# A change to a kernel

A Trainium2 kernel in Tile. Each change is traced through the code before it is run; then its result is given, and at the end why.

## The inputs

From the reference program:

~~~python
D_MODEL = 1024
BATCH = 1
SEQ = 1024
DEPTH = 1
N_MEM = 256
A_HEADS = 4
A_HEAD_DIM = 64
A_V_DIM = 2 * A_HEAD_DIM
B_GROUPS = ((128, 1), (512, 4), (2048, 16))
B_HEADS_PER_GROUP = 4
B_HEAD_DIM = 128
C_HEADS = 4
C_HEAD_DIM = 128
N_BRANCHES = 3
BRANCH_WIDTH = 512
D_FF = -(-8 * D_MODEL // (3 * 256)) * 256
Q_BLOCK = 128
EPS = 1e-6
ALIBI_MAX_BIAS = 8.0
A_QK_COLS = A_HEADS * 2 * A_HEAD_DIM
A_V_COLS = A_HEADS * A_V_DIM
B_COLS = len(B_GROUPS) * B_HEADS_PER_GROUP * B_HEAD_DIM
C_Q_COLS = C_HEADS * C_HEAD_DIM
IN_SIZES = (A_QK_COLS, A_QK_COLS, A_V_COLS, B_COLS, B_COLS, B_COLS, C_Q_COLS)
D_IN = sum(IN_SIZES)
DEPTH_2 = 2
MEM_LEN = 256
HEAD_DIM = 64
N_MIX_HEADS = D_MODEL // HEAD_DIM
N_MEM_HEADS = 4
N_TOK_HEADS = N_MIX_HEADS - N_MEM_HEADS
TOK_WIDTH = N_TOK_HEADS * HEAD_DIM
MEM_WIDTH = N_MEM_HEADS * HEAD_DIM
MIX_WIDTH = TOK_WIDTH + MEM_WIDTH
Q_LORA = 384
KV_LORA = 256
QK_NOPE = 64
QK_ROPE = 32
V_DIM = HEAD_DIM
QK_DIM = QK_NOPE + QK_ROPE
CONV_W = 4
def setup_inputs(seed=0):
    out = dict(first_inputs(seed))
    for name, value in second_inputs(seed + 1).items():
        if name != "x":
            out[name + "_2"] = value
    return out
def setup_inputs(seed=0):
    import zlib
    import numpy as np
    out = dict(_drawn_inputs(seed))
    spreads = {}
    factors = {'norm_mix': 3.367,
     'b_gate': 8.0,
     'a_q_norm': 5.952,
     'a_k_norm': 6.366,
     'a_lambda_k1': 8.0,
     'a_lambda_q2': 8.0,
     'a_subln': 6.578,
     'b_q_norm': 8.0,
     'b_k_norm': 8.0,
     'mem_norm': 8.0,
     'c_q_norm': 8.0,
     'c_k_norm': 8.0,
     'norm_ffn': 3.95,
     'mem_2': 3.108,
     'mla_q_norm_2': 8.0,
     'mla_w_uq_2': 2.713,
     'mla_kv_norm_2': 8.0,
     'lru_conv_b_2': 6.271,
     'lru_b_rgate_2': 64.0,
     'lru_b_igate_2': 64.0,
     'w_mem_kv_2': 2.995,
     'ln_g_2': 3.972,
     'ln_b_2': 3.506}
    for name, (base, spread) in spreads.items():
        noise = np.random.default_rng([zlib.crc32(name.encode()), seed]).standard_normal(out[name].shape)
        drawn = base * np.exp(spread * noise) if base else spread * noise
        out[name] = __import__('jax').numpy.asarray(drawn.astype(out[name].dtype))
    for name, factor in factors.items():
        out[name] = (out[name] * factor).astype(out[name].dtype)
    return out
~~~

## The kernel

This version passes the check below. Parts that the changes do not touch are left out, as marked.

~~~python
import math
from contextlib import ExitStack, contextmanager
from itertools import chain, islice
import concourse.bass as bass
import concourse.tile as tile
from concourse import mybir
from concourse.masks import make_identity
F32 = mybir.dt.float32
F32R = mybir.dt.float32r
F16 = mybir.dt.float16
I32 = mybir.dt.int32
AF = mybir.ActivationFunctionType
ALU = mybir.AluOpType
AX = mybir.AxisListType
PSUM = bass.MemoryType.PSUM
DRAM = bass.MemoryType.DRAM
P = 128
T = 1024
D = 1024
NTB = T // P
DFF = 2816
EPS = 1e-6
ALPHA = 4.0 ** 0.25
LAMBDA_INIT = 0.8 - 0.6 * math.exp(-0.3 * 0)
SLOPES_A = [2.0 ** (-8.0 * i / 4) for i in range(1, 5)]
SLOPES_B = [2.0 ** (-8.0 * i / 12) for i in range(1, 13)]
DILATION = [1, 4, 16]
MASKED = -(2.0 ** 100)
INV_FREQ = [
    float.fromhex(s)
    for s in (
        "0x1.0000000000000p+0", "0x1.1feb340000000p-1", "0x1.43d1360000000p-2", "0x1.6c310e0000000p-3",
        "0x1.99999a0000000p-4", "0x1.ccab860000000p-5", "0x1.030dc40000000p-5", "0x1.235a720000000p-6",
        "0x1.47ae140000000p-7", "0x1.7089380000000p-8", "0x1.9e7c6e0000000p-9", "0x1.d22a500000000p-10",
        "0x1.0624de0000000p-10", "0x1.26d42c0000000p-11", "0x1.4b96be0000000p-12", "0x1.74eea60000000p-13",
    )
]
def two_pi_parts(n, bits):
    from fractions import Fraction
    two_pi = Fraction(6283185307179586476925286766559005768394, 10 ** 39)
    parts = []
    for i in range(n):
        e = math.floor(math.log2(float(two_pi)))
        q = Fraction(2) ** (e - bits + 1)
        v = (two_pi // q) * q if i < n - 1 else Fraction(float(two_pi))
        parts.append(float(v))
        two_pi -= v
    return parts
def run(*generators):
    for _ in chain(*generators):
        pass
class Kernel:
    def __init__(self, tc, ins, out):
        self.tc, self.nc, self.I, self.out = tc, tc.nc, ins, out
        self.n, self.banks = 0, {}
    BASE = {"wr": 2, "wh": 4, "wl": 4, "st1": 10, "st2": 8, "st4": 8, "st8": 4, "st8i": 1, "st12": 2, "lw": 1}
    PHASES = [
        {"hl": 2, "oa": 1, "bb": 1, "bst": 2, "bcs": 2, "gt": 2},
        {"pe2": 2, "px2": 2},
        {"ct": 2, "hl": 7, "rp": 1, "kr": 2},
        {"e0": 5, "hl": 4, "mv": 2, "av2": 1, "av": 1},
        {"e": 2, "hl": 3, "av2": 1, "av": 1},
        {"u2": 4, "gb": 2, "hl": 1, "lhl": 1, "lt": 2, "bns": 2, "av": 1},
    ]
    MID = [
        {"pa": 9, "pe": 6, "px": 2, "nm": 2, "sq": 2, "ev": 3},
        {"pb": 8, "u": 4, "nm": 2, "ev": 2},
    ]
    BANKS = [
        {"mm": 3, "sc": 2, "tr": 2, "pv": 1},
        {},
        {},
        {"sc": 3, "tr": 2, "pv": 2},
        {"sc": 2, "tr": 2, "pv": 1},
        {"mm": 2, "lp": 1, "lg": 1, "sc": 1, "tr": 1, "pv": 1},
    ]
    @contextmanager
    def phase(self, i):
        with self.tc.tile_pool(name=f"p{i}", bufs=1, reuse_waits="tile") as self.work, self.psum(**self.BANKS[i]):
            self.pools = {
                tag: (pool, n)
                for pool, tags in ((self.base, self.BASE), (self.mid, self.MID[i > 1]), (self.work, self.PHASES[i]))
                for tag, n in tags.items()
            }
            yield
    @contextmanager
    def psum(self, **tags):
        outer = self.banks
        if not tags:
            yield
            return
        with self.tc.tile_pool(name=self.name("ps"), bufs=1, space=PSUM, reuse_waits="tile") as pool:
            self.banks = {**outer, **{tag: (pool, n) for tag, n in tags.items()}}
            for tag in tags:
                self.ps(tag)
            yield
        self.banks = outer
    def name(self, s):
        self.n += 1
        return f"{s}{self.n}"
    def sb(self, tag, shape, dtype=F32):
        pool, bufs = self.pools[tag]
        return pool.tile(list(shape), dtype, name=self.name(tag), tag=tag, bufs=bufs)
    def pa(self, shape=(P, 1024), dtype=F32):
        return self.sb("pa", shape, dtype)
    def pb(self, shape=(P, 1024), dtype=F32):
        return self.sb("pb", shape, dtype)
    def pe(self, shape=(P, 1024), dtype=F32):
        return self.sb("pe", shape, dtype)
    def px(self, shape=(P, 1024), dtype=F32):
        return self.sb("px", shape, dtype)
    def hl(self, heads=0, tag="hl"):
        if heads:
            t = self.sb("hl", (P, 1024), F32R)
            v = t[:, :heads * P].rearrange("p (h i e) -> p h i e", h=heads, i=2)
            return t, v[:, :, 0, :], v[:, :, 1, :]
        t = self.sb(tag, (P, 2, 512), F32R)
        return t, t[:, 0, :], t[:, 1, :]
    def ev(self, shape=(P, 512), dtype=F32):
        return self.sb("ev", shape, dtype)
    def tt(self, name, shape=(P, 8, 512)):
        return self.tp.tile(list(shape), F32R, name=self.name(name), tag="t", bufs=4)
    def th_operand(self, name):
        return [t[:, i:i + 4, :] for t in (self.tt(name), self.tt(name)) for i in (0, 4)]
    def st(self, n):
        return self.sb(f"st{n}", (P, n))
    def ps(self, tag, n=512):
        pool, bufs = self.banks[tag]
        return pool.tile([P, n], F32, name=self.name(tag), tag=tag, bufs=bufs)
    def scratch(self, shape, s="scr"):
        nm = self.name(s)
        return self.dram.tile(list(shape), F32, name=nm, tag=nm)
    def dma(self, out, in_):
        self.nc.sync.dma_start(out=out, in_=in_)
    def split(self, h, l, src, scale=None):
        nc = self.nc
        if scale is None:
            nc.scalar.copy(h, src)
            nc.vector.tensor_sub(l, src, h.bitcast(F32))
        else:
            nc.scalar.activation(out=h, in_=src, func=AF.Copy, scale=scale)
            nc.vector.scalar_tensor_tensor(
                out=l, in0=src, scalar=scale, in1=h.bitcast(F32), op0=ALU.mult, op1=ALU.subtract
            )
    def weights(self, parts, a, b, eng=None):
        n = a * b
        ts = [self.sb(tag, (P, 1024), dt) for tag, dt in (("wr", F32), ("wh", F32R), ("wl", F32R))]
        raw, hi, lo = [t[:, :n].rearrange("p (a b) -> p a b", a=a) for t in ts]
        for dst, src in parts:
            self.dma(dst(raw), src)
        self.nc.scalar.copy(ts[1][:, :n], ts[0][:, :n])
        (eng or self.weight_lo).tensor_tensor(
            out=ts[2][:, :n], in0=ts[0][:, :n], in1=ts[1][:, :n].bitcast(F32), op=ALU.subtract
        )
        return hi, lo
    def slab(self, w, c0, n=128):
        k = w.shape[0] // P
        h, l = self.weights([(lambda t: t, w.rearrange("(k p) m -> p k m", p=P)[:, :, c0:c0 + n])], k, n)
        return [(h[:, i, :], l[:, i, :]) for i in range(k)]
    def pieces(self, w, c0, n, eng=None, order=None):
        k = w.shape[0] // P
        out = {}
        for i in order or range(0, k, 2):
            m = min(2, k - i)
            src = w[i * P:(i + m) * P, c0:c0 + n].rearrange("(k p) m -> p k m", p=P)
            h, l = self.weights([(lambda t: t, src)], m, n, eng)
            out.update({i + j: (h[:, j, :], l[:, j, :]) for j in range(m)})
        return out
    def mm3(self, out, pairs):
        terms = [t for (ah, al), (bh, bl) in pairs for t in ((ah, bh), (ah, bl), (al, bh))]
        self.mmf(out, terms)
    def mmw(self, out, pairs, side, first):
        if not first:
            return self.mm3(out, pairs)
        head, tail = [], []
        for (ah, al), (bh, bl) in pairs:
            head += [(ah, bh), (al, bh) if side else (ah, bl)]
            tail.append((ah, bl) if side else (al, bh))
        self.mmf(out, head + tail)
    def mmf(self, out, pairs, stop=True):
        n = len(pairs)
        for i, (a, b) in enumerate(pairs):
            self.nc.tensor.matmul(out, lhsT=a, rhs=b, start=(i == 0), stop=(stop and i == n - 1))
    def rstd(self, ss, n, d):
        nc = self.nc
        r = self.st(n)
        nc.gpsimd.tensor_scalar(r, ss, 1.0 / d, EPS, op0=ALU.mult, op1=ALU.add)
        nc.gpsimd.tensor_tensor(out=r, in0=r, in1=self.neghalf.to_broadcast([P, n]), op=ALU.pow)
        return r
    def row_rstd(self, x, d):
        ss = self.st(2)
        for i in range(2):
            junk = self.sb("sq", (P, 512))
            self.nc.scalar.activation(
                out=junk[:, :d // 2], in_=x[:, i * d // 2:(i + 1) * d // 2], func=AF.Square, accum_out=ss[:, i:i + 1]
            )
        s1 = self.st(1)
        self.nc.gpsimd.tensor_tensor(out=s1, in0=ss[:, 0:1], in1=ss[:, 1:2], op=ALU.add)
        return self.rstd(s1, 1, d)
    def transpose4(self, srcs, rows=P):
        ps = self.ps("tr")
        for j, s in enumerate(srcs):
            self.nc.tensor.transpose(ps[:rows, j * P:(j + 1) * P], s, self.ident)
        return ps
    def to_fm(self, src, dst, tb):
        for half in range(2):
            ps = self.transpose4([src[:, (half * 4 + j) * P:(half * 4 + j + 1) * P] for j in range(4)])
            v = ps.rearrange("p (c t) -> p c t", c=4)
            h, l = dst(half, tb)
            self.split(h, l, v)
    def constants(self):
        nc, c, I = self.nc, self.cst, self.I
        self.ident = c.tile([P, P], F32, name="ident")
        make_identity(nc, self.ident)
        self.neghalf = c.tile([P, 1], F32, name="neghalf")
        nc.gpsimd.memset(self.neghalf, -0.5)
        self.neg1 = c.tile([P, 1], F32, name="neg1")
        nc.gpsimd.memset(self.neg1, -1.0)
        self.base_e = c.tile([P, 1], F32, name="base_e")
        nc.gpsimd.memset(self.base_e, math.e)
        self.ident_r = c.tile([P, P], F32R, name="ident_r")
        nc.vector.tensor_copy(self.ident_r, self.ident)
        m = self.ev((P, P))
        nc.gpsimd.memset(m, 0.0)
        nc.gpsimd.affine_select(
            out=m, in_=m, pattern=[[-1, P]], compare_op=ALU.is_ge, fill=MASKED, base=0, channel_multiplier=1
        )
        self.mask_r = c.tile([P, P], F32R, name="mask_r")
        nc.vector.tensor_copy(self.mask_r, m)
    def small_constants(self):
        nc, c, I = self.nc, self.cst, self.I
        lv = self.ev((P, 4, 64))
        for i, k in enumerate(("a_lambda_q1", "a_lambda_k1", "a_lambda_q2", "a_lambda_k2")):
            self.dma(lv[:, i, :], I[k][0:1, :].to_broadcast([P, 64]))
        prod = self.ev((P, 2, 64))
        for i in range(2):
            nc.vector.tensor_tensor(out=prod[:, i], in0=lv[:, 2 * i], in1=lv[:, 2 * i + 1], op=ALU.mult)
        dots = self.st(2)
        nc.vector.tensor_reduce(out=dots, in_=prod, axis=AX.X, op=ALU.add)
        ex = self.st(2)
        nc.gpsimd.tensor_tensor(out=ex, in0=self.base_e.to_broadcast([P, 2]), in1=dots, op=ALU.pow)
        self.neglam = c.tile([P, 1], F32, name="neglam")
        nc.vector.tensor_sub(self.neglam, ex[:, 1:2], ex[:, 0:1])
        nc.vector.tensor_scalar(self.neglam, self.neglam, LAMBDA_INIT, None, op0=ALU.subtract)
        g = c.tile([P, 6], F32, name="gains")
        for i, k in enumerate(("a_q_norm", "a_k_norm")):
            for j in range(2):
                self.dma(g[j * 64:j * 64 + 64, i:i + 1], I[k].rearrange("o d -> d o"))
        for i, k in enumerate(("b_q_norm", "b_k_norm", "c_q_norm", "c_k_norm")):
            self.dma(g[:, 2 + i:3 + i], I[k].rearrange("o d -> d o"))
        self.gk = c.tile([P, 3], F32, name="gk")
        for i, s in enumerate((-(64 ** -0.5), -(128 ** -0.5), 128 ** -0.5)):
            nc.vector.scalar_tensor_tensor(
                out=self.gk[:, i:i + 1], in0=g[:, 2 * i:2 * i + 1], scalar=s, in1=g[:, 2 * i + 1:2 * i + 2],
                op0=ALU.mult, op1=ALU.mult,
            )
        self.g_sub = c.tile([P, 1], F32, name="g_sub")
        self.dma(self.g_sub, I["a_subln"].rearrange("o d -> d o"))
        nc.vector.tensor_scalar(self.g_sub, self.g_sub, 1.0 - LAMBDA_INIT, None, op0=ALU.mult)
        self.hb_gate = c.tile([P, 24], F32, name="hb_gate")
        self.dma(self.hb_gate, I["b_gate"].rearrange("o (c p) -> p (o c)", p=P))
        nc.vector.tensor_scalar(self.hb_gate, self.hb_gate, 0.5, None, op0=ALU.mult)
        self.gains_mla = c.tile([P, 5], F32, name="gains_mla")
        self.dma(self.gains_mla[:, 0:3], I["mla_q_norm_2"].rearrange("o (c p) -> p (o c)", p=P))
        self.dma(self.gains_mla[:, 3:5], I["mla_kv_norm_2"].rearrange("o (c p) -> p (o c)", p=P))
    def rope_tables(self):
        nc, c = self.nc, self.cst
        self.cos = c.tile([P, NTB, 16], F32, name="cos")
        self.sin2 = c.tile([P, NTB, 2, 16], F32, name="sin2")
        pi_ = self.sb("st8i", (P, NTB), I32)
        self.dma(pi_, self.I["positions_2"].rearrange("o (b p) -> p (o b)", p=P))
        pf = self.st(8)
        nc.vector.tensor_copy(pf, pi_)
        ang = self.ev((P, NTB, 16))
        for j in range(16):
            nc.vector.tensor_scalar(ang[:, :, j], pf, INV_FREQ[j], None, op0=ALU.mult)
        k = self.ev((P, NTB, 16))
        magic = 1.5 * 2.0 ** 23
        nc.vector.tensor_scalar(k, ang, 1.0 / (2.0 * math.pi), magic, op0=ALU.mult, op1=ALU.add)
# ... lines 280 to 289 left out
    def head_norm(self, ps, nh, hd):
        nc = self.nc
        sq = self.sb("sq", (P, 512))
        nc.scalar.activation(out=sq, in_=ps, func=AF.Square)
        ss = self.st(nh)
        nc.vector.tensor_reduce(out=ss, in_=sq.rearrange("p (h d) -> p h d", h=nh), axis=AX.X, op=ALU.add)
        r = self.rstd(ss, nh, hd)
        out = self.sb("nm", (P, 512))
        nc.vector.tensor_tensor(
            out=out.rearrange("p (h d) -> p h d", h=nh), in0=ps.rearrange("p (h d) -> p h d", h=nh),
# ... lines 300 to 302 left out
    def mem_operand(self, src, gain):
        nc = self.nc
        ht = [self.pa((P, 4, 256), F32R) for _ in range(4)]
        for mb in range(2):
            m = self.pe()
            self.dma(m, src[mb * P:(mb + 1) * P, :])
            if gain is not None:
                r = self.row_rstd(m, D)
                xs = self.px()
                nc.vector.scalar_tensor_tensor(out=xs, in0=m, scalar=r, in1=gain, op0=ALU.mult, op1=ALU.mult)
                m = xs
# ... lines 314 to 316 left out
    def mem_operands(self):
        gain = self.pa()
        self.dma(gain, self.I["mem_norm"][0:1, :].to_broadcast([P, D]))
        self.mem_op = self.mem_operand(self.I["mem"][0], gain)
        self.mem_op_2 = self.mem_operand(self.I["mem_2"][0], None)
    def mem_kv(self):
        nc, I = self.nc, self.I
# ... lines 324 to 326 left out
        for part in range(2):
            w = self.pieces(I["w_mem_kv"][0], part * 512, 512)
            for mb in range(2):
                ps = self.ps("mm")
                c = slice(mb * P, (mb + 1) * P)
                self.mmw(ps, [(op(k, c), w[k]) for k in range(8)], 1, mb == 0)
# ... lines 333 to 342 left out
    def mem_kv_2(self):
        I = self.I
# ... lines 345 to 348 left out
        for layer in range(2):
            w = I["w_mem_kv_2"][layer]
            for c in range(2):
                s = self.slab(w, c * P)
                ps = self.ps("mm")
                self.mm3(ps[:, :256], [(s[k], op(k, full)) for k in range(8)])
                t, h, l = self.hl()
# ... lines 356 to 360 left out
            for mb in range(2):
                c = slice(mb * P, (mb + 1) * P)
                ps = self.ps("mm")
                self.mmw(ps[:, :256], [(op(k, c), s[k]) for k in range(8)], 1, mb == 0)
                t, h, l = self.hl(4)
                self.split(h, l, ps[:, :256].rearrange("p (h e) -> p h e", h=4))
                self.dma(self.mv[layer][c], t[:, :512].bitcast(F32).rearrange("p (h e) -> p h e", h=4))
    def make_hT(self):
        nc, I = self.nc, self.I
        self.hT = [self.tt("hT", (P, 4, T)) for _ in range(4)]
        gain = self.pa()
        for tb in range(NTB):
            c = slice(tb * P, (tb + 1) * P)
            x = self.pe()
            self.dma(x, I["x"][0, c, :])
            if tb == 0:
                self.dma(gain, I["norm_mix"][0:1, :].to_broadcast([P, D]))
            r = self.row_rstd(x, D)
            xs = self.px()
            nc.vector.scalar_tensor_tensor(out=xs, in0=x, scalar=r, in1=gain, op0=ALU.mult, op1=ALU.mult)
            self.to_fm(xs, lambda half, tb: (self.hT[half][:, :, c], self.hT[2 + half][:, :, c]), tb)
# ... lines 382 to 384 left out
    def hT_lhs(self, k, tb, g):
        out = []
        for t in (self.hT[k // 4], self.hT[2 + k // 4]):
            t = t[:, k % 4, :]
            if g == 0:
                out.append(t[:, tb * P:(tb + 1) * P])
            elif g == 1:
                r, j = tb // 2, tb % 2
                out.append(t.rearrange("p (i r) -> p r i", r=4)[:, r, j * P:(j + 1) * P])
            else:
                out.append(t.rearrange("p (i r) -> p r i", r=8)[:, tb, :])
        return tuple(out)
    def hT_rhs(self, k, th):
        return tuple(t[:, k % 4, th * 512:(th + 1) * 512] for t in (self.hT[k // 4], self.hT[2 + k // 4]))
    def in_proj(self, c0, g, evac, w=None):
        w = w or self.pieces(self.I["w_in"][0], c0, 512)
        for tb in range(NTB):
            ps = self.ps("mm")
            self.mmw(ps, [(self.hT_lhs(k, tb, g), w[k]) for k in range(8)], 1, tb == 0)
            evac(tb, ps)
            yield
    def gates(self):
        nc, I = self.nc, self.I
        self.gate_s = [[self.scratch([P, 512], "gate") for _ in range(2)] for _ in range(24)]
        for c in range(24):
            w = self.slab(I["w_gate"][0], c * P)
            for th in range(2):
                ps = self.ps("mm")
                self.mmw(ps, [(w[k], self.hT_rhs(k, th)) for k in range(8)], 0, th == 0)
                t = self.sb("gt", (P, 512))
                nc.scalar.activation(out=t, in_=ps, func=AF.Tanh, scale=0.5, bias=self.hb_gate[:, c:c + 1])
                self.dma(self.gate_s[c][th], t)
                yield
    def evac_qk(self, dst, nh, hd, scale):
        def f(tb, ps):
            n = self.head_norm(ps, nh, hd)
            tp = self.transpose4([n[:, j * P:(j + 1) * P] for j in range(4)])
            t, h, l = self.hl()
            self.split(h, l, tp, scale=scale)
            for i in range(2):
                self.dma(
                    dst[:, i, :, tb * P:(tb + 1) * P].rearrange("h p t -> p h t"),
                    t[:, i, :].bitcast(F32).rearrange("p (h t) -> p h t", h=4),
                )
        return f
    def evac_v2(self, dst):
        def f(tb, ps):
            t, h, l = self.hl()
            self.split(h, l, ps)
            self.dma(dst[tb * P:(tb + 1) * P], t.bitcast(F32))
        return f
    def evac_v(self, dst):
        def f(tb, ps):
            t = self.ev()
            self.nc.vector.tensor_copy(t, ps)
            self.dma(dst[tb * P:(tb + 1) * P, :], t)
        return f
    def proj_a(self, w0):
        self.aq = self.scratch([4, 2, P, T], "aq")
        self.ak = self.scratch([4, 2, P, T], "ak")
        self.av = self.scratch([T, 2, 512], "av")
        yield from self.in_proj(0, 0, self.evac_qk(self.aq, 8, 64, None), w0)
        yield from self.in_proj(512, 0, self.evac_qk(self.ak, 8, 64, self.gk[:, 0:1]))
        yield from self.in_proj(1024, 0, self.evac_v2(self.av))
    def attn_a(self):
        nc = self.nc
        bias = self.pa((P, 1920), F16)
        for i in range(4):
            w = 480
            it = self.ev((P, w), I32)
            nc.gpsimd.iota(it, pattern=[[1, w]], base=i * w - 896, channel_multiplier=-1)
            ft = self.ev((P, w))
            nc.vector.tensor_copy(ft, it)
            nc.vector.scalar_tensor_tensor(out=ft, in0=ft, scalar=-1.0, in1=ft, op0=ALU.mult, op1=ALU.max)
            nc.scalar.activation(out=bias[:, i * w:(i + 1) * w], in_=ft, func=AF.Copy, scale=SLOPES_A[0])
        for hd in range(4):
            if hd:
                nb = self.pa((P, 1920), F16)
                nc.scalar.activation(out=nb, in_=bias, func=AF.Copy, scale=SLOPES_A[hd] / SLOPES_A[hd - 1])
                bias = nb
            q, k1, k2 = [], [], []
            for c in range(2):
                t = [self.pa(dtype=F32R) for _ in range(3)]
                rows = slice(c * 64, c * 64 + 64)
                for i in range(2):
# ... lines 470 to 475 left out
                k2.append(t[2])
            v = [self.pa((P, 8, P), F32R) for _ in range(2)]
            for i in range(2):
                self.dma(
                    v[i].bitcast(F32), self.av[:, i, hd * P:(hd + 1) * P].rearrange("(k p) e -> p k e", p=P)
                )
            for th in range(2):
                o = self.sb("oa", (P, 4, P))
                for t in range(4):
# ... lines 485 to 488 left out
                    for c in range(2):
                        s = self.pe()
                        m2 = self.st(2)
                        for hf in range(2):
                            ps = self.ps("sc")
                            cols = slice(hf * 512, hf * 512 + 512)
                            self.mmf(ps, [(q[c][:, tb * P:(tb + 1) * P], k1[c][:, cols]),
# ... lines 496 to 500 left out
                            )
                        nm = self.st(1)
                        nc.vector.tensor_reduce(out=nm, in_=m2, axis=AX.X, op=ALU.min)
                        l = self.st(1)
                        nc.scalar.activation(out=s, in_=s, func=AF.Exp, scale=-1.0, bias=nm, accum_out=l)
                        es.append(s)
                        ls.append(l)
# ... lines 508 to 521 left out
                    yield
                sq = self.sb("sq", (P, 4, P))
                nc.scalar.activation(out=sq, in_=o, func=AF.Square)
                ss = self.st(4)
                nc.vector.tensor_reduce(out=ss, in_=sq, axis=AX.X, op=ALU.add)
                r = self.rstd(ss, 4, 128)
                on = self.sb("nm", (P, 4, P))
                nc.vector.tensor_tensor(out=on, in0=o, in1=r.unsqueeze(2).to_broadcast([P, 4, P]), op=ALU.mult)
                tp = self.transpose4([on[:, t, :] for t in range(4)])
                self.store_out(0, hd, th, tp, self.g_sub)
    def pair_pv(self, es, v, outs):
        nc = self.nc
        pv = self.ps("pv")[:, :256]
        for kc in range(0, 8, 2):
            tp = self.transpose4([es[j][:, k * P:(k + 1) * P] for k in (kc, kc + 1) for j in range(2)])
            t = self.px((P, 2, 512), F32R)
            self.split(t[:, 0, :], t[:, 1, :], tp)
            for i in range(2):
                h, l = t[:, 0, i * 256:i * 256 + 256], t[:, 1, i * 256:i * 256 + 256]
                terms = [(v[0][:, kc + i, :], h), (v[1][:, kc + i, :], h), (v[0][:, kc + i, :], l)]
                for j, (a, b) in enumerate(terms):
                    nc.tensor.matmul(pv, lhsT=a, rhs=b, start=(kc + i + j == 0), stop=(kc + i + j == 9))
            if kc < 6:
                yield
        oT = self.ev((P, 256))
        nc.scalar.copy(oT, pv)
        tp = self.transpose4([oT[:, j * P:(j + 1) * P] for j in range(2)])
        for j, (o, scale) in enumerate(outs):
            nc.scalar.activation(out=o, in_=tp[:, j * P:(j + 1) * P], func=AF.Copy, scale=scale)
    def store_out(self, branch, chunk, th, src, scale):
        t, h, l = self.hl()
        self.split(h, l, src, scale=scale)
        self.dma(self.outT[branch][th][:, :, chunk, :], t.bitcast(F32))
    def proj_c(self):
        self.cq = self.scratch([4, 2, P, T], "cq")
        yield from self.in_proj(6144, 0, self.evac_qk(self.cq, 4, 128, None))
    def softmax_rows(self, tiles, e, scale):
# ... lines 559 to 561 left out
        for i, ps in enumerate(tiles):
            nm = self.st(4)[:, :n]
            nc.vector.tensor_reduce(
                out=nm, in_=ps.rearrange("p (t k) -> p t k", t=n), axis=AX.X, op=ALU.max, negate=True
            )
            if scale != 1.0:
                nc.vector.tensor_scalar(nm, nm, scale, None, op0=ALU.mult)
            for t in range(n):
                nc.scalar.activation(
                    out=e[:, i * n + t, :], in_=ps[:, t * 256:(t + 1) * 256], func=AF.Exp,
                    scale=scale, bias=nm[:, t:t + 1], accum_out=l[:, i * n + t:i * n + t + 1],
                )
        nc.vector.reciprocal(r, l)
        nc.gpsimd.tensor_tensor(out=e, in0=e, in1=r.unsqueeze(2).to_broadcast([P, 4, 256]), op=ALU.mult)
    def attn_c(self):
        for hd in range(4):
            q = [self.pa(dtype=F32R) for _ in range(2)]
            kv = self.pa((P, 2, 512), F32R)
            kt = kv[:, 0, :].rearrange("p (i k) -> p i k", i=2)
            v = kv[:, 1, :].rearrange("p (k i e) -> p k i e", k=2, i=2)
# ... lines 582 to 586 left out
            for th in range(2):
                banks = []
                for i in range(2):
                    ps = self.ps("sc")
                    for t in range(2):
                        c = slice((th * 4 + i * 2 + t) * P, (th * 4 + i * 2 + t + 1) * P)
                        self.mm3(ps[:, t * 256:(t + 1) * 256], [((q[0][:, c], q[1][:, c]), (kt[:, 0, :], kt[:, 1, :]))])
                    banks.append(ps)
                e = self.pe((P, 4, 256))
                self.softmax_rows(banks, e, 1.0)
                pv = self.ps("pv")
                for kc in range(2):
                    tp = self.transpose4([e[:, t, kc * P:(kc + 1) * P] for t in range(4)])
                    _, ph, pl = self.hl()
                    self.split(ph, pl, tp)
                    mm = self.nc.tensor.matmul
                    mm(pv, lhsT=v[:, kc, 0, :], rhs=ph, start=(kc == 0), stop=False)
                    mm(pv, lhsT=v[:, kc, 0, :], rhs=pl, start=False, stop=False)
                    mm(pv, lhsT=v[:, kc, 1, :], rhs=ph, start=False, stop=(kc == 1))
                self.store_out(2, hd, th, pv, None)
                yield
    def proj_b(self, g):
        bq, bk, bv = self.scratch([4, P, T], "bq"), self.scratch([4, P, T], "bk"), self.scratch([T, 512], "bv")
        self.bqkv[g] = (bq, bk, bv)
        def qk(dst, scale):
            def f(tb, ps):
                n = self.head_norm(ps, 4, 128)
                tp = self.transpose4([n[:, j * P:(j + 1) * P] for j in range(4)])
                t = self.ev()
                if scale is None:
                    self.nc.scalar.copy(t, tp)
                else:
                    self.nc.scalar.activation(out=t, in_=tp, func=AF.Copy, scale=scale)
                self.dma(
                    dst[:, :, tb * P:(tb + 1) * P].rearrange("h p t -> p h t"), t.rearrange("p (h t) -> p h t", h=4)
                )
# ... lines 623 to 626 left out
    def b_distance(self, g):
        nc = self.nc
        var, w = [(1, 256), (2, 256), (1, 128)][g]
        n = var * w
        it = self.ev((P, n), I32)
        pattern, base = [([[0, 1], [1, 256]], -64), ([[-128, 2], [1, 256]], 0), ([[0, 1], [1, 128]], 0)][g]
        nc.gpsimd.iota(it, pattern=pattern, base=base, channel_multiplier=-1)
        tt = self.px((P, 2, 512))
        dist, pen = tt[:, 0, :n], tt[:, 1, :n]
        nc.vector.tensor_copy(dist, it)
# ... lines 637 to 645 left out
    def token_rows(self, ap, g, th):
        if g == 0:
            return ap[th * 512:(th + 1) * 512, :].rearrange("(t p) c -> p t c", p=P)
        if g == 1:
            return ap.rearrange("(j p r) c -> p r j c", p=P, r=4)[:, 2 * th:2 * th + 2]
        return ap.rearrange("(p r) c -> p r c", r=8)[:, 4 * th:4 * th + 4]
    def attn_b(self, g):
# ... lines 653 to 662 left out
        for hd in range(4):
            slope = SLOPES_B[g * 4 + hd] * DILATION[g]
            bias = self.sb("bb", (P, n))
            nc.vector.scalar_tensor_tensor(out=bias, in0=dist, scalar=slope, in1=pen, op0=ALU.mult, op1=ALU.add)
            q, k, v = self.pa(), self.pa(), self.pa((P, 8, P))
            self.dma(q, bq[hd])
            self.dma(k, bk[hd])
# ... lines 670 to 676 left out
            for th in range(2):
                e = self.pe((P, 4, width))
                bank = None
                for t in range(4):
                    tb = th * 4 + t
                    if t % per_bank == 0:
                        bank = self.ps("sc")
                    if g == 0:
                        lo, hi = max(0, tb * P - 64), min(T, tb * P + 192)
# ... lines 686 to 702 left out
                    if w < width:
                        z = e[:, t, 0:64] if off else e[:, t, w:width]
                        nc.gpsimd.memset(z, 0.0)
                pt = self.px((P, 2, 4, P))
                for kc in range(nch):
                    tp = self.transpose4([e[:, t, kc * P:(kc + 1) * P] for t in range(4)])
# ... lines 709 to 711 left out
                    else:
                        nc.vector.tensor_copy(d, tp)
                pv = self.ps("pv")
                for t in range(4):
                    tb = th * 4 + t
# ... lines 717 to 720 left out
                    else:
                        ch = [tb]
                    self.mmf(pv[:, t * P:(t + 1) * P], [(pt[:, kc, t, :], v[:, c, :]) for kc, c in enumerate(ch)])
                o = self.sb("ev", (P, 4, P))
                nc.scalar.copy(o.rearrange("p a b -> p (a b)"), pv)
                rows = self.token_rows(ob[:, cols], g, th)
                if g == 1:
# ... lines 728 to 740 left out
    def combine_b(self):
        nc = self.nc
        for tb in range(NTB):
# ... lines 744 to 746 left out
            for g in range(3):
                self.dma(s[:, g].rearrange("p h s -> p (h s)"), self.b_out[g][1][rows])
            o01, o2 = self.pa((P, 2, 512)), self.ev()
            for g, o in enumerate((o01[:, 0, :], o01[:, 1, :], o2)):
                self.dma(o, self.b_out[g][0][rows])
                og.append(o)
            nm, l = s[:, :, :, 0], s[:, :, :, 1]
            mn = self.st(4)
            nc.vector.tensor_tensor(out=mn, in0=nm[:, 0], in1=nm[:, 1], op=ALU.min)
            nc.vector.tensor_tensor(out=mn, in0=mn, in1=nm[:, 2], op=ALU.min)
            w = self.sb("st12", (P, 3, 4))
            nc.vector.tensor_tensor(out=w, in0=nm, in1=mn.unsqueeze(1).to_broadcast([P, 3, 4]), op=ALU.subtract)
            nc.scalar.activation(out=w, in_=w, func=AF.Exp, scale=-1.0)
            wl = self.sb("st12", (P, 3, 4))
# ... lines 761 to 774 left out
            tp = self.transpose4([og[0][:, j * P:(j + 1) * P] for j in range(4)])
            t, h, lo = self.hl(tag="px")
            self.split(h, lo, tp)
            th, c = tb // 4, slice(tb % 4 * P, (tb % 4 + 1) * P)
# ... lines 779 to 782 left out
            yield
    PE8 = (("pe",) * 4, ("pe", "pe", "pe2", "pe2"))
    def merge_and_out(self):
        nc, I = self.nc, self.I
        gain = self.pa()
        self.dma(gain, I["norm_ffn"][0:1, :].to_broadcast([P, D]))
        self.h2T, self.x1 = [], []
        for th in range(2):
            ops = []
            for b in range(3):
# ... lines 793 to 798 left out
                else:
                    tags = ("px", "px", "px2", "px2") if b == 2 else self.PE8[b if th == 0 else 1]
                    ts = [self.sb(tag, (P, 2, 512), F32R) for tag in tags]
                    for i in range(2):
                        for j in range(2):
                            self.dma(ts[2 * i + j].bitcast(F32), self.outT[b][th][:, i, 2 * j:2 * j + 2])
                    ops.append(lambda k, ts=ts: (ts[k // 2][:, k % 2, :], ts[2 + k // 2][:, k % 2, :]))
            mh = [self.pa((P, 2, 512), F32R) for _ in range(8)]
            for oc in range(8):
                acc = None
                for i, b in enumerate((0, 1, 2)):
                    w = self.slab(I["w_branch"][0, b], oc * P)
                    ps = self.ps("mm")
                    self.mm3(ps, [(w[k], ops[b](k)) for k in range(4)])
                    g = self.ev()
                    self.dma(g, self.gate_s[b * 8 + oc][th])
                    nc.vector.scalar_tensor_tensor(out=g, in0=g, scalar=1.0, in1=ps, op0=ALU.add, op1=ALU.mult)
                    if acc is None:
                        acc = self.sb("nm", (P, 512))
                        first = g
                    elif i == 1:
# ... lines 820 to 828 left out
            for ch in range(2):
                w = self.pieces(I["w_out"][0], ch * 512, 512)
                for t in range(4):
                    ps = self.ps("mm")
                    self.mmw(ps, [(lhs(k, t), w[k]) for k in range(8)], 1, t == 0)
                    xc = x1[t][:, ch * 512:(ch + 1) * 512]
                    nc.vector.tensor_tensor(out=xc, in0=xc, in1=ps, op=ALU.add)
                    if ch == 1:
                        r = self.row_rstd(x1[t], D)
                        xs = self.px()
                        nc.vector.scalar_tensor_tensor(out=xs, in0=x1[t], scalar=r, in1=gain, op0=ALU.mult, op1=ALU.mult)
                        c = slice(t * P, (t + 1) * P)
# ... lines 841 to 843 left out
    def fm_rhs(self, x, k, th):
        t = x[th]
        return t[k // 4][:, k % 4, :], t[2 + k // 4][:, k % 4, :]
    def fm_lhs(self, x, k, tb):
        c = slice(tb % 4 * P, (tb % 4 + 1) * P)
        t = x[tb // 4]
        return t[k // 4][:, k % 4, c], t[2 + k // 4][:, k % 4, c]
    def ffn(self):
        nc, I = self.nc, self.I
        groups = [(0, 4), (4, 4), (8, 4), (12, 4), (16, 3), (19, 3)]
        self.xres = [self.scratch([P, D], "xres") for _ in range(NTB)]
        for gi, (c0, n) in enumerate(groups):
            acts = []
            for c in range(c0, c0 + n):
                wg = self.slab(I["w_ffn_gate"][0], c * P)
                wu = self.slab(I["w_ffn_up"][0], c * P)
                ah, al = self.pa(dtype=F32R), self.pa(dtype=F32R)
                for th in range(2):
                    pg, pu = self.ps("mm"), self.ps("mm")
                    self.mmw(pg, [(wg[k], self.fm_rhs(self.h2T, k, th)) for k in range(8)], 0, th == 0)
                    s = self.ev()
                    nc.scalar.activation(out=s, in_=pg, func=AF.Silu)
                    self.mmw(pu, [(wu[k], self.fm_rhs(self.h2T, k, th)) for k in range(8)], 0, th == 0)
# ... lines 867 to 878 left out
            for i, (ch, tb) in enumerate(order):
                if ch not in w:
                    w[ch] = down(ch)
                ps = self.ps("mm")
                c = slice(tb * P, (tb + 1) * P)
                self.mmw(ps, [((acts[k][0][:, c], acts[k][1][:, c]), w[ch][k]) for k in range(n)], 1, tb == 0)
# ... lines 885 to 888 left out
    def finish_x(self, x, tb):
        self.dma(self.xres[tb], x)
        hT, c = self.xT[tb // 4], slice(tb % 4 * P, (tb % 4 + 1) * P)
        self.to_fm(x, lambda half, _: (hT[half][:, :, c], hT[2 + half][:, :, c]), tb)
    def fm_proj(self, w, c0, evac, ths=(0, 1), tag="mm"):
        s = self.slab(w, c0)
        for th in ths:
            ps = self.ps(tag)
            self.mmw(ps, [(s[k], self.fm_rhs(self.xT, k, th)) for k in range(8)], 0, th == ths[0])
            evac(th, ps)
            yield
    def gate_2(self, w, c0, cs=range(8), ths=(0, 1), tag="ev"):
        nc = self.nc
        for c in cs:
            def f(th, ps, c=c):
                t = self.sb(tag, (P, 512))
                nc.scalar.activation(out=t, in_=ps, func=AF.Tanh, scale=0.5)
                nc.vector.scalar_tensor_tensor(out=t, in0=t, scalar=1.0, in1=ps, op0=ALU.add, op1=ALU.mult)
                self.dma(self.sg[c][th], t)
            yield from self.fm_proj(w, c0 + c * P, f, ths)
    def q_mem_2(self, w, c0, ths=(0, 1)):
        for c in range(2):
            def f(th, ps, c=c):
                t, h, l = self.hl()
                self.split(h, l, ps)
                self.dma(
                    self.qm[:, c * P:(c + 1) * P, th * 512:(th + 1) * 512].rearrange("i p t -> p i t"), t.bitcast(F32)
                )
            yield from self.fm_proj(w, c0 + c * P, f, ths)
    def stacked_pv(self, es, v, kcs, dst, on_pool=False):
        nc = self.nc
        pv = self.ps("pv")
        for i, (kc, t0) in enumerate(kcs):
            tp = self.ps("tr")
            for t in range(t0, 4):
                nc.tensor.transpose(tp[:, t * P:(t + 1) * P], es[t][:, kc * P:(kc + 1) * P], self.ident)
            _, ph, pl = self.hl()
            c = slice(t0 * P, 512)
            self.split(ph[:, c], pl[:, c], tp[:, c])
            nc.tensor.matmul(pv[:, c], lhsT=v[:, kc, :], rhs=ph[:, c], start=(i == 0), stop=False)
            nc.tensor.matmul(pv[:, c], lhsT=v[:, kc, :], rhs=pl[:, c], start=False, stop=(i == len(kcs) - 1))
        o = self.sb("av", (P, 512))
        nc.scalar.copy(o[0:64], pv[64:128])
        if on_pool:
            o2 = self.sb("av2", (P, 512))
            nc.scalar.copy(o2[0:64], pv[0:64])
            nc.gpsimd.tensor_tensor(out=o[0:64], in0=o[0:64], in1=o2[0:64], op=ALU.add)
        else:
            nc.vector.tensor_tensor(out=o[0:64], in0=o[0:64], in1=pv[0:64], op=ALU.add)
        self.dma(dst, o[0:64])
    def mem_attn_2(self, layer, th):
        nc = self.nc
        for hd in range(4):
            page, v = self.pb(dtype=F32R), self.sb("nm" if layer else "mv", (P, 2, P), F32R)
            q, k1, k2 = page[:, 0:512], page[:, 512:768], page[:, 768:1024]
            rows = slice(hd * 64, hd * 64 + 64)
# ... lines 945 to 952 left out
            n = 2 if layer == 0 else 4
            tiles = [self.ps("sc", n * 256) for _ in range(4 // n)]
            for t in range(4):
                c = slice(t * P, (t + 1) * P)
# ... lines 957 to 964 left out
    Y_ORDER = (6, 7, 0, 1, 2, 3, 4, 5)
    def mix_y(self, tok, sg, th, pages=None):
# ... lines 967 to 973 left out
        for c in self.Y_ORDER:
            a, b = self.ev(), self.sb("nm", (P, 512))
            self.dma(a, tok[c][th])
            self.dma(b, sg[c][th])
# ... lines 978 to 980 left out
    def ln_gains(self, layer):
        self.gb = [self.sb("gb", (P, D)) for _ in range(2)]
        for t, k in zip(self.gb, ("ln_g_2", "ln_b_2")):
            self.dma(t, self.I[k][layer:layer + 1, :].to_broadcast([P, D]))
    def mix_u(self, xres, th):
        u = [self.sb("u2" if th else "u", (P, D)) for _ in range(4)]
        for t in range(4):
            self.dma(u[t], xres[th * 4 + t])
        return u
    def mix_w(self, layer, ch):
        return self.pieces(self.I["w_out_2"][layer], ch * 512, 512, self.nc.vector, (6, 0, 2, 4))
    def mix_out(self, w, y, u, th, ch, first, norm=None):
        for t in range(4):
            ps = self.ps("mm")
            c = slice(t * P, (t + 1) * P)
            self.mmw(ps, [((y[k][0][:, c], y[k][1][:, c]), w[k]) for k in self.Y_ORDER], 1, first and t == 0)
            uc = u[t][:, ch * 512:(ch + 1) * 512]
            self.nc.vector.scalar_tensor_tensor(out=uc, in0=uc, scalar=ALPHA, in1=ps, op0=ALU.mult, op1=ALU.add)
            if norm:
                norm(u[t], th * 4 + t)
            yield
    def norm_x(self, u, tb):
        self.layer_norm(u)
        if tb % 4 == 0:
            self.xT[tb // 4] = self.th_operand("xT")
        self.finish_x(u, tb)
    def norm_out(self, u, tb):
        self.layer_norm(u)
        self.dma(self.out[0, tb * P:(tb + 1) * P, :], u)
    def layer_norm(self, u):
        nc = self.nc
        bs = self.sb("bns", (P, 2, nc.vector.BN_STATS_DIM))
        for i in range(2):
            nc.vector.bn_stats(out=bs[:, i, :], in_=u[:, i * 512:(i + 1) * 512])
        mv = self.st(2)
        nc.vector.bn_aggr(out=mv, in_=bs)
        r = self.rstd(mv[:, 1:2], 1, 1.0)
        nc.vector.tensor_scalar(u, u, mv[:, 0:1], r, op0=ALU.subtract, op1=ALU.mult)
        nc.vector.tensor_tensor(out=u, in0=u, in1=self.gb[0], op=ALU.mult)
        nc.gpsimd.tensor_tensor(out=u, in0=u, in1=self.gb[1], op=ALU.add)
    def rope(self, out, x, tb, nh):
        nc = self.nc
        halves = lambda t: t.rearrange("p h (a b) -> p h a b", a=2)
        cos = self.cos[:, tb].unsqueeze(1).unsqueeze(1).to_broadcast([P, nh, 2, 16])
        tmp = self.sb("rp", (P, nh, 32))
        for i in range(2):
            nc.vector.tensor_tensor(
                out=tmp[:, :, i * 16:i * 16 + 16], in0=x[:, :, 16 - i * 16:32 - i * 16],
                in1=self.sin2[:, tb, i].unsqueeze(1).to_broadcast([P, nh, 16]), op=ALU.mult,
            )
        nc.vector.tensor_tensor(out=halves(out), in0=halves(x), in1=cos, op=ALU.mult)
        nc.vector.tensor_tensor(out=out, in0=out, in1=tmp, op=ALU.add)
    def mla_in(self):
        nc, I = self.nc, self.I
# ... lines 1035 to 1037 left out
        for part, (c0, n, nch, g0) in enumerate(((0, 384, 3, 0), (384, 288, 2, 3))):
            w = self.pieces(w_in, c0, n)
            d = nch * P
            for th in range(2):
                cs = []
                if part == 1:
                    kps = self.ps("tr")
                for t in range(4):
                    tb = th * 4 + t
                    ps = self.ps("mm")
                    self.mmw(ps[:, :n], [(self.fm_lhs(self.xT, k, tb), w[k]) for k in range(8)], 1, tb == 0)
                    sq = self.sb("nm", (P, 512))
                    ss = self.st(1)
                    nc.scalar.activation(out=sq[:, :d], in_=ps[:, :d], func=AF.Square, accum_out=ss)
                    r = self.rstd(ss, 1, d)
                    if t % 2 == 0:
# ... lines 1054 to 1072 left out
    def mla_kv(self, cT):
        nc, I = self.nc, self.I
# ... lines 1075 to 1079 left out
        for pair in range(6):
# ... lines 1081 to 1083 left out
            for th in range(2):
                ps = self.ps("mm")
                self.mmw(ps, [((h_[:, k, :], l_[:, k, :]), rhs(3 + k, th)) for k in range(2)], 0, th == 0)
                t, h, l = self.hl()
# ... lines 1088 to 1092 left out
        for half in range(2):
# ... lines 1094 to 1096 left out
            for tb in range(NTB):
                ps = self.ps("mm")
                self.mmw(ps[:, :384], [(lhs(3 + k, tb), (h_[:, k, :], l_[:, k, :])) for k in range(2)], 1, tb == 0)
                t, h, l = self.hl(6)
# ... lines 1101 to 1105 left out
    def mla_q(self, cT):
        nc, I = self.nc, self.I
        self.qT = self.scratch([2, 12 * 96, T], "qT")
        lhs = lambda k, tb: tuple(t[:, tb * P:(tb + 1) * P] for t in cT[k])
        for s in range(3):
            w = self.pieces(I["mla_w_uq_2"][0], s * 384, 384)
            for th in range(2):
                qs = []
                for t in range(4):
                    tb = th * 4 + t
                    ps = self.ps("mm")
                    self.mmw(ps[:, :384], [(lhs(k, tb), w[k]) for k in range(3)], 1, tb == 0)
                    if t % 2 == 0:
# ... lines 1119 to 1134 left out
    def mla_attn(self, th):
        nc = self.nc
        nk = 512 * (th + 1)
        for hd in range(12):
# ... lines 1139 to 1155 left out
            for t in range(4):
# ... lines 1157 to 1159 left out
                if th == 1:
                    e0 = t * 512 + t * (t + 1) // 2 * P
                    e = unit[:, e0:e0 + n]
                    ps, off = self.ps("sc", 1024), 0
                else:
                    if t % 2 == 0:
                        ep = self.sb("e0", (P, 2, 512))
                    e = ep[:, t % 2, :]
                    if t != 1:
                        ps = self.ps("sc")
                    off = P if t == 1 else 0
                for lo in range(0, n, 512):
# ... lines 1172 to 1193 left out
    def lru_constants(self):
        nc, I, c = self.nc, self.I, self.mid
        v6 = lambda ap: ap.rearrange("o (c p) -> p (o c)", p=P)
        self.cw = c.tile([P, 4, 6], F32, name="conv_w")
        for t in range(4):
            self.dma(self.cw[:, t, :], v6(I["lru_conv_w_2"][0, t:t + 1, :]))
        lc = c.tile([P, 6, 6], F32, name="lru_c")
# ... lines 1201 to 1224 left out
        self.u_tail = c.tile([P, 6, 3], F32, name="u_tail")
        nc.vector.memset(self.u_tail, 0.0)
        self.h_tail = c.tile([P, 6], F32, name="h_tail")
# ... lines 1228 to 1238 left out
    def lru(self, th):
# ... lines 1240 to 1242 left out
        for c in range(6):
# ... lines 1244 to 1247 left out
            xc, dd, tau, ti, u = page[:, :512], page[:, 512:], taus[:, c % 3, :], page2[:, :512], page2[:, :515]
            gw = self.sb("nm", (P, 4, P), F32R)
            self.dma(gw.bitcast(F32), self.gw[:, c])
            nc.gpsimd.tensor_copy(u[:, 0:3], self.u_tail[:, c, :])
            def f(th, ps):
                nc.scalar.copy(u[:, 3:515], ps)
                nc.scalar.activation(out=xc, in_=ps, func=AF.Identity, scale=self.cw[:, 3, col], bias=self.conv_b[:, col])
# ... lines 1255 to 1291 left out
    def run(self):
        tc, nc = self.tc, self.nc
        pool = lambda name: tc.tile_pool(name=name, bufs=1, reuse_waits="tile")
        with tc.tile_pool(name="dram", bufs=1, space=DRAM) as self.dram, pool("cst") as self.cst, pool("base") as self.base:
            self.outT = [[self.scratch([P, 2, 4, 512], "outT") for _ in range(2)] for _ in range(3)]
            self.bqkv, self.b_out = {}, {}
            with pool("t") as self.tp, ExitStack() as self.shared:
                with pool("mid0") as self.mid:
                    with self.phase(0):
# ... lines 1301 to 1314 left out
                        self.interleave((rest, 66), (self.gates(), 48))
                    self.shared.enter_context(self.psum(mm=5, tr=3))
                    with self.phase(1):
                        self.weight_lo = nc.vector
# ... lines 1319 to 1323 left out
    def interleave(self, *streams):
        live = [[g, n, 0] for g, n in streams]
        while live:
            s = min(live, key=lambda s: s[2] / s[1])
            s[2] += 1
            if next(s[0], self) is self:
                live.remove(s)
    def block_2(self):
        I = self.I
# ... lines 1333 to 1345 left out
        self.shared.close()
        with self.psum(mm=1):
            with self.phase(3):
                run(self.mla_attn(0), self.mem_attn_2(0, 0), self.mem_attn_2(0, 1))
# ... lines 1350 to 1379 left out
_INS = [
# ... lines 1381 to 1387 left out
def kernel(**inputs):
# ... lines 1389 to 1393 left out
    for name in _INS:
        a = np.ascontiguousarray(inputs[name])
        arrays["in_" + name] = a
        aps[name] = nc.dram_tensor("in_" + name, a.shape, mybir.dt.from_np(a.dtype), kind="ExternalInput").ap()
    out = nc.dram_tensor("out_0", (1, T, D), F32, kind="ExternalOutput").ap()
# ... lines 1399 to 1403 left out
~~~

## The check

Each version is built for the chip and then run in the instruction-level simulator with its race detector on. The run must end, and the outputs must be finite and agree with the reference within bounds. A version can fail by a data race, a semaphore race, a deadlock, NaN or inf, wrong values, a read of memory that it has not written, or a refusal by the build. The simulator fills memory that was never written with NaN and refuses most reads of bytes that still belong to an earlier tile. Tile gives a tile its slot at its first write; tiles of one tag take their slots in the order in which the code first writes them, while other ready work may be reordered; a deadlock over slots is found when the kernel is built.

## Change 1, to the kernel above

~~~diff
--- before.py
+++ after.py
@@ -63,7 +63,7 @@
         {"u2": 4, "gb": 2, "hl": 1, "lhl": 1, "lt": 2, "bns": 2, "av": 1},
     ]
     MID = [
-        {"pa": 9, "pe": 6, "px": 2, "nm": 2, "sq": 2, "ev": 3},
+        {"pa": 9, "pe": 5, "px": 3, "nm": 2, "sq": 2, "ev": 3},
         {"pb": 8, "u": 4, "nm": 2, "ev": 2},
     ]
     BANKS = [
~~~

### Trace

**Step 1. The diff.** There is one hunk, on the first row of `MID`, which serves phases 0 and 1 (`self.MID[i > 1]`). Tag `pe` goes from 6 slots to 5 and tag `px` goes from 2 to 3. No shape, index, PSUM bank or DMA line changes.

**Step 2. Space.** A `pe` tile and a `px` tile are each at most (P, 1024) F32, which is 4096 bytes per partition; (P, 2, 512) and (P, 4, 256) have the same size. The change is -4096 + 4096 = 0 bytes in the `mid0` pool, so nothing new is asked of SBUF.

**Step 3. `px` with three slots.** Its users are `self.px()` in `make_hT`, `pair_pv`, `b_distance`, `attn_b`, `mem_operand` and `merge_and_out`, along with `self.hl(tag="px")` in `combine_b` and the two `px` tiles that b = 2 takes through `self.sb` in `merge_and_out`. An extra slot only lets a first write start earlier. Every `px` tile printed here is written by its own instructions before it is read, so no unwritten bytes become visible.

**Step 4. `pe` in phase 0.** `make_hT` holds one `x` per token block, and `mem_operand` one `m` per block. `attn_c` and `attn_b` hold one `e` per `th`. `attn_a` makes two `s` tiles for each `t`, kept in `es`. Can five slots starve it? If one pair is still being consumed by `pair_pv` while the next is made, four or more are live. The consuming lines and the interleaving are left out, so this neither supports nor excludes a fault.

**Step 5. `pe` in phase 1.** The deciding lines are `PE8 = (("pe",) * 4, ("pe", "pe", "pe2", "pe2"))` and `tags = ("px", "px", "px2", "px2") if b == 2 else self.PE8[b if th == 0 else 1]`. At th = 0:
- b = 0 takes `PE8[0]`, four `pe` tiles.
- b = 1 takes `PE8[1]`, two `pe` and two `pe2`.
- b = 2 takes two `px` and two `px2`.

That makes 4 + 2 = 6 `pe` tiles, exactly the old count. The other branch before `else` is left out. The expression `b if th == 0 else 1` distinguishes b = 0 from b = 1 only at th = 0, which fits both reaching this branch there.

**Step 6. Are the six live together?** `ops.append(lambda k, ts=ts: ...)` keeps each set, and the loop `for oc in range(8)` with `for i, b in enumerate((0, 1, 2))` reads `ops[b](k)` for k = 0..3 on every trip. The b = 0 tiles are read at oc = 0, at oc = 3 and last at oc = 7. No b = 0 tile can be released before the matmuls of (oc 7, b 0).

**Step 7. The sixth first write.** Slots 0..3 go to b = 0 and slot 4 to b = 1's `ts[0]`. The DMA into b = 1's `ts[1]` needs a sixth slot, so it waits for the release of a b = 0 tile. For b = 1, k = 2 and k = 3 read `ts[1][:, k % 2, :]`, so the group at (oc 0, b 1) cannot finish.

**Step 8. Could reordering run (oc 7, b 0) first?** Each group allocates `ps = self.ps("mm")`, and phase 1 has `self.psum(mm=5, tr=3)`. Tiles of tag `mm` are first written in code order. The (0, 1) tile can be started by its k = 0 matmuls but never finishes, so it keeps its slot; the (1, 1), (2, 1), (3, 1) and (4, 1) tiles would do the same. Even with every other group draining, five stuck tiles fill the tag by oc = 4. The evacuation buffer `g = self.ev()` has three slots and jams sooner, since a `g` for (0, 1), (1, 1) and (2, 1) needs its unfinished `ps`. The `mm` tile of (7, 0) is the 22nd in order and is never reached. The cycle is therefore closed: `ts[1]` waits on (7, 0), and (7, 0) waits on PSUM slots held by groups needing `ts[1]`.

**Step 9. Does the third `px` slot or `pe2` help?** Tags do not lend slots: b = 1 asks for `pe` by name, while b = 2 uses only two `px`. The new slot stays unused by these operands.

**Step 10. Weighing.** Space and `px` are harmless, and phase 0 remains open on unseen lines. The shortage in `merge_and_out` holds on every schedule: six `pe` operands live across the whole `oc` loop against five slots. The one reservation is the unseen branch, against which the index expression speaks strongly. The forecast is a slot deadlock, found while the kernel is built.

Verdict before the run: it deadlocks (chance of passing: 5 in 100).

### Result

The version deadlocked.

~~~text
DeadlockException: Deadlock detected!
Tile pe2340_11017 (needed by I-11021, InstDMACopy from kernel.py::134) is waiting for a slot of tag 'pe' of pool 'mid0' (bufs=5); all of that tag's slots are held by pe2335_11008, pe2336_11009, pe2337_11010, pe2338_11011, pe2339_11016.
Tile ev2375_11130 (needed by I-11131, InstDMACopy from kernel.py::134) is waiting for a slot of tag 'ev' of pool 'mid0' (bufs=3); all of that tag's slots are held by ev2359_11059, ev2365_11082, ev2370_11105.
Tile pe22555_11980 (needed by I-11984, InstDMACopy from kernel.py::134) is waiting for a slot of tag 'pe2' of pool 'p1' (bufs=2); all of that tag's slots are held by pe22341_11018, pe22342_11019.
Tile px22560_11991 (needed by I-11995, InstDMACopy from kernel.py::134) is waiting for a slot of tag 'px2' of pool 'p1' (bufs=2); all of that tag's slots are held by px22345_11026, px22346_11027.
Tile mm2396_11211 (needed by I-11212, InstMatmult from kernel.py::183) is waiting for a slot of tag 'mm' of pool 'ps2331' (bufs=5); all of that tag's slots are held by mm2364_11069, mm2374_11117, mm2380_11140, mm2385_11163, mm2390_11188.
Tile wh2404_11254 (needed by I-11257, InstTensorCopy from kernel.py::151) is waiting for a slot of tag 'wh' of pool 'base' (bufs=4); all of that tag's slots are held by wh2362_11064, wh2378_11135, wh2394_11206, wh2399_11229.
Tile wr2414_11299 (needed by I-11302, InstDMACopy from kernel.py::134) is waiting for a slot of tag 'wr' of pool 'base' (bufs=2); all of that tag's slots are held by wr2403_11253, wr2409_11276.
If the tiles on a line above must be live at the same time, raise bufs= for their tag or give some of them another tag.
  line 1399, in kernel: with tile.TileContext(nc, schedule_with_timeline_sim=True) as tc:
~~~

## Trying a fix

Step 7 found it: `pe2340` is b = 1's `ts[1]`, `pe2335` to `pe2338` are b = 0's four tiles and `pe2339` is b = 1's `ts[0]`. The sixth operand needs the slot that the change gave to `px`, so the second tag of `PE8[1]` must name `px`.

~~~diff
--- before.py
+++ after.py
@@ -782,5 +782,5 @@
                 )
             yield
-    PE8 = (("pe",) * 4, ("pe", "pe", "pe2", "pe2"))
+    PE8 = (("pe",) * 4, ("pe", "px", "pe2", "pe2"))
     def merge_and_out(self):
         nc, I = self.nc, self.I
~~~

At th = 0 the operands now take 4 + 1 = 5 `pe` and 1 + 2 = 3 `px` tiles, matching both counts, with equal tile sizes. The risk is in the left-out `x1` lines: the name `PE8` makes it likely that they use the same rows, leaving one `px` tile held and two for `xs`, as before. If they name `pe` directly, a second shortage could appear. Phase 0 with five `pe` slots is also partly unseen, but the message shows no jam there. Chance of passing: 87 in 100.

The patched version passed the check.

The run confirms the relabelled operand; the patched version was not run on a chip. The patch cures the fault for the check and keeps both counts of the change. It gives up spare `px` room: at th = 0 the branch operands hold all three slots. "must name `px`" is too strong: by the same count, the first tag of `PE8[1]` would serve at th = 0. The forecast's `x1` use guessed at left-out lines; the pass does not show which tags they name.

## Why change 1 failed

Tiles that must be live together need a slot each under their own tag. The message states this, and in the code `ops` keeps every branch's tiles for the whole `oc` loop. Before the change `"pe": 6` met the demand of the two `PE8` rows at th = 0, four and two tiles, with nothing to spare.

On a chip. The build stops while the instructions are being ordered, so no program exists and nothing reaches a chip.

The trace in hindsight. The forecast was right, for the right cause: steps 5 to 7 decided it.

Step 8 differs from the run in its detail. "five stuck tiles fill the tag by oc = 4" is a bound that lets every other group drain; they do not, and the tag fills sooner. Counting allocation names, the held `mm` tiles are those of (0, 1), (1, 0), (1, 1), (1, 2) and (2, 0), and the wait is at (2, 1), oc = 2. So "PSUM slots held by groups needing `ts[1]`" is true of only two of the five; the other three read branch 0 or 2 and are behind the full `ev` tag. "a `g` for (0, 1), (1, 1) and (2, 1)" names the wrong occupants: the held `ev` tiles are those of (0, 0), (0, 1) and (0, 2). Its 22nd place for (7, 0) recounts correctly.

Step 4 rested on left-out lines; the message shows no phase 0 tile holding a `pe` slot, and the patched version passed with five `pe` slots there. Step 5 inferred the unseen branch, and the six consecutive `pe` names bear it out at th = 0.

To carry over. When a change takes a slot from a tag, count all tiles of that tag that must be live at once, among them those that closures or lists keep alive across a whole loop and those whose tag names come through a table such as `PE8`; an unchanged byte total says nothing about this.
